# A change to a kernel

A Trainium2 kernel in Tile. Each change is traced through the code before it is run; then its result is given, and at the end why.

## The inputs

From the reference program:

~~~python
D_MODEL = 1024
BATCH = 1
SEQ = 256
DEPTH = 2
GRID_W = 64
CTX_LEN = 256
N_EVEN = (DEPTH + 1) // 2
N_ODD = DEPTH // 2
EPS = 1e-6
CHUNK = 64
HA = 8
DKA = 64
DVA = 64
WA = HA * DVA
HB = 8
PB = 64
D_INNER = HB * PB
N_GROUPS = 2
D_STATE = 128
CONV_W = 5
XBC_DIM = D_INNER + 2 * N_GROUPS * D_STATE
REC_SPLITS = (HA * DKA, HA * DKA, HA * DKA, WA, WA, D_INNER, D_INNER, N_GROUPS * D_STATE, N_GROUPS * D_STATE, HB, HB)
IN_COLS = 3 * HA * DKA + 2 * WA + 2 * D_INNER + 2 * N_GROUPS * D_STATE + 2 * HB
H_C = 8
NOPE = 128
ROPE = 64
VH = 128
Q_LORA = 384
KV_LORA = 256
ROPE_THETA = 10000.0
Q_BLOCK = 128
ATTN_SCALE = 1.0 / math.sqrt(NOPE + ROPE)
N_EXPERTS = 16
EXPERT_FF = 1024
CAP_FACTOR = 2
DEPTH_2 = 1
D_MIX = D_MODEL
GDN_HEADS = 4
GDN_DK = 128
GDN_DV = 128
GDN_CONV = 5
GDN_CHUNK = 64
GDN_QK_W = GDN_HEADS * GDN_DK
GDN_V_W = GDN_HEADS * GDN_DV
GDN_COLS = 2 * GDN_QK_W + 2 * GDN_V_W + 4 * GDN_HEADS
RWKV_HEADS = 8
RWKV_HD = 64
RWKV_W = RWKV_HEADS * RWKV_HD
def setup_inputs(seed=0):
    out = dict(first_inputs(seed))
    for name, value in second_inputs(seed + 1).items():
        if name != "x":
            out[name + "_2"] = value
    return out
def setup_inputs(seed=0):
    import zlib
    import numpy as np
    out = dict(_drawn_inputs(seed))
    spreads = {}
    factors = {'norm_mix': 5.152,
     'norm_ffn': 4.665,
     'norm_out': 2.689,
     'conv_b': 6.129,
     'lb_gamma': 8.0,
     'd_skip': 11.329,
     'hgrn_norm': 8.0,
     'mamba_norm': 7.495,
     'q_norm': 8.0,
     'kv_norm': 8.0,
     'w_kr': 3.249,
     'c_ctx_2': 55.752,
     'ada_b_2': 2.876,
     'norm1_g_2': 8.0,
     'gdn_a_log_2': 13.451,
     'gdn_norm_w_2': 64.0,
     'rwkv_w2_2': 64.0,
     'rwkv_a0_2': 8.0,
     'rwkv_a2_2': 5.002,
     'rwkv_k_k_2': 64.0,
     'rwkv_k_a_2': 8.0,
     'rwkv_gn_w_2': 64.0,
     'rwkv_gn_b_2': 64.0,
     'norm2_g_2': 46.192,
     'final_norm_g_2': 7.611,
     'ctx_2': 8.0,
     'gdn_dt_bias_2': 7.291,
     'rwkv_w0_2': 8.0,
     'peer_w_query_2': 5.198,
     'peer_sub_keys_2': 5.165,
     'peer_down_2': 6.387,
     'peer_up_2': 5.219}
    for name, (base, spread) in spreads.items():
        noise = np.random.default_rng([zlib.crc32(name.encode()), seed]).standard_normal(out[name].shape)
        drawn = base * np.exp(spread * noise) if base else spread * noise
        out[name] = jnp.asarray(drawn.astype(out[name].dtype))
    for name, factor in factors.items():
        out[name] = (out[name] * factor).astype(out[name].dtype)
    return out
~~~

## The kernel

This version passes the check below. Parts that the changes do not touch are left out, as marked.

~~~python
import itertools
import math
from contextlib import ExitStack
import numpy as np
import concourse.bass as bass
from concourse import mybir
F32 = mybir.dt.float32
I32 = mybir.dt.int32
U32 = mybir.dt.uint32
AF = mybir.ActivationFunctionType
OP = mybir.AluOpType
AX = mybir.AxisListType
PSUM = bass.MemoryType.PSUM
BIG = 1.0e30
D = 1024
NCH = 8
# ... lines 17 to 40 left out
    same = (part // 64) == (free // 64)
# ... lines 42 to 82 left out
    for n, _ in COL_ITEMS:
# ... lines 84 to 125 left out
class Net:
    def __init__(self, nc, tc, es, a, out, probe=None):
        self.nc, self.tc, self.es, self.a, self.out = nc, tc, es, a, out
# ... lines 129 to 133 left out
        self.sm = es.enter_context(tc.tile_pool(name="small", bufs=2))
        self.pp = es.enter_context(tc.tile_pool(name="psum", bufs=1, space=PSUM))
    def ps(self, tag="ps"):
        return self.pp.tile([128, 512], F32, name=tag, tag=tag, bufs={"ps": 4, "acc": 4}[tag])
    def ev(self, out, in_, scale=None):
        self.n_ev += 1
        if self.n_ev % 2:
            if scale is None:
                self.nc.scalar.copy(out, in_)
            else:
                self.nc.scalar.mul(out, in_, scale)
        elif scale is None:
            self.nc.vector.tensor_copy(out, in_)
        else:
            self.nc.vector.tensor_scalar(out, in_, scale, None, OP.mult)
    def tr(self, out, in_):
        k = in_.shape[0]
        self.nc.tensor.transpose(out, in_, self.c("ident")[0:k, 0:k])
    def mm(self, out, lhsT, rhs, start, stop, **kw):
        self.nc.tensor.matmul(out, lhsT, rhs, start=start, stop=stop, **kw)
# ... lines 154 to 166 left out
    def small(self, shape, name, dtype=F32, bufs=2):
        return self.sm.tile(shape, dtype, name=name, tag=name, bufs=bufs)
# ... lines 169 to 176 left out
        for _ in range(3):
# ... lines 178 to 222 left out
    def open_ring(self, es, n):
        ring = (self.pool(es, "ring"), n)
        self.rings.append(ring)
        es.callback(self.rings.remove, ring)
        self.turn = 0
    def wtile(self):
        t = self.turn % sum(n for _, n in self.rings)
        self.turn += 1
        for pool, n in self.rings:
            if t < n:
                return pool.tile([128, 2048], F32, name="w", tag="w", bufs=n)
            t -= n
    def load(self, out, in_):
        self.nc.sync.dma_start(out, in_)
    def load2(self, out, in_):
        self.nc.gpsimd.dma_start(out, in_)
    def row_bcast(self, pool, name, src, n):
        t = pool.tile([128, n], F32, name=name)
        self.load(t, bass.AP(tensor=src.tensor, offset=src.offset, ap=[[0, 128], [1, n]]))
        return t
    def moe(self, layer, xs, A, B, rows, right=False, spare=0):
        nc, tc, a = self.nc, self.tc, self.a
        ns = len(xs)
        M = 32 * ns
        G = 128 // M
        Wg = D // G
        ncf = Wg // 128
        with ExitStack() as es:
            if spare:
                self.open_ring(es, spare)
            X = self.pool(es, f"moe{layer}", right)
            qcol = X.tile([128, 2, ns, 4], F32, name="qcol")
            P = self.pool(es, f"moer{layer}", right)
            wr = P.tile([128, 8, 16], F32, name="wr")
            self.load(wr, a["w_router"][layer].rearrange("(k p) e -> p k e", p=128))
            flat = [t for st in (xs[::-1]) for t in st]
            strm = [s for s in reversed(range(ns)) for _ in range(2)]
# ... lines 260 to 266 stand in the diff
            nr = 16 * ns
            work = self.wtile()
            lg = work[0:16, 0:512]
            self.ev(lg[:, 0:128 * nt], p[0:16, 0:128 * nt])
            p = self.ps("acc")
            sm = P.tile([128, 2, ns, 16], F32, name="sm")
            for t in range(nt):
                self.tr(p[:, 16 * t:16 * t + 16], lg[:, 128 * t:128 * t + 128])
            for s in range(ns):
                t = 2 * (ns - 1 - s)
                nc.vector.tensor_copy(sm[:, :, s], p[:, 16 * t:16 * t + 32].rearrange("p (i e) -> p i e", e=16))
            red = P.tile([128, 2, ns, 1], F32, name="red")
            def wide(x):
                return x.to_broadcast([128, 2, ns, 16])
            nc.vector.tensor_reduce(red, sm, AX.X, OP.max)
# ... lines 282 to 286 left out
            p = self.ps("acc")
# ... lines 288 to 307 left out
                p = self.ps("acc")
# ... lines 309 to 311 left out
            p = self.ps("acc")
# ... lines 313 to 318 left out
            def gather(g):
                xg = X.tile([128, 8, 4, ns, 32], F32, name="xg", tag="xg", bufs=2)
                for s in range(ns):
                    for c4 in range(2):
                        p = self.ps("acc")
                        for q in range(4):
                            k = 4 * c4 + q
                            for i in range(2):
                                self.mm(p[:, 128 * q:128 * q + 128], xh[2 * (ns - 1 - s) + i][:, 128 * k:128 * k + 128],
                                        hot[s][i][:, 128 * g:128 * g + 128], i == 0, i == 1)
                        for q in range(4):
                            k = 4 * c4 + q
                            src = p[:, 128 * q:128 * q + 128].rearrange("p (e k) -> p e k", k=32)
                            sc, sh = A[:, c4, q, s:s + 1], B[:, c4, q, s:s + 1]
                            if q % 2:
                                nc.scalar.activation(xg[:, k, :, s], src, AF.Identity, bias=sh, scale=sc)
                            else:
                                nc.vector.tensor_scalar(xg[:, k, :, s], src, sc, sh, OP.mult, OP.add)
                return xg
            P = self.pool(es, f"moee{layer}", right)
            xg = gather(0)
            m5 = [self.gate_bcast(P, rows, 5, s, f"m5_{s}", "acc") for s in range(ns)]
            for g in range(4):
                y = [P.tile([128, D], F32, name=f"y{s}", tag=f"y{s}", bufs=1) for s in range(ns)]
                for el in range(4):
                    e = 4 * g + el
                    gp, up = self.ps("acc"), self.ps("acc")
                    for k2 in range(4):
                        wt = []
                        for n in ("w_gate", "w_up"):
                            t = self.wtile()
                            v = t.rearrange("p (k n) -> p k n", k=2)
                            self.load(v, a[n][layer, e, 256 * k2:256 * k2 + 256].rearrange("(k p) n -> p k n", p=128))
                            wt.append(v)
                        for k in range(2):
                            kk = 2 * k2 + k
                            for acc, v in ((gp, wt[0]), (up, wt[1])):
                                for j in range(G):
                                    self.mm(acc[M * j:M * j + M, 0:Wg], xg[:, kk, el].rearrange("p s k -> p (s k)"),
                                            v[:, k, Wg * j:Wg * j + Wg], kk == 0, kk == 7, tile_position=(0, M * j))
                    hid = P.tile([128, Wg], F32, name="hid", tag="hid", bufs=1)
                    nc.scalar.activation(hid, gp[:, 0:Wg], AF.Tanh, scale=0.5)
                    nc.vector.scalar_tensor_tensor(hid, hid, 1.0, gp[:, 0:Wg], OP.add, OP.mult)
                    nc.vector.scalar_tensor_tensor(hid, up[:, 0:Wg], 0.5, hid, OP.mult, OP.mult)
                    p = self.ps("acc")
                    for q in range(ncf):
                        self.tr(p[:, 128 * q:128 * q + 128], hid[:, 128 * q:128 * q + 128])
                    hidT = P.tile([128, ncf, 128], F32, name="hidT", tag="hidT", bufs=2)
                    nc.scalar.copy(hidT.rearrange("p q n -> p (q n)"), p[:, 0:Wg])
                    yp = self.ps("acc")
                    for f2 in range(4):
                        t = self.wtile()
                        v = t.rearrange("p (k n) -> p k n", k=2)
                        self.load(v, a["w_down"][layer, e, 256 * f2:256 * f2 + 256].rearrange("(k p) n -> p k n", p=128))
                        for k in range(2):
                            jf, q = divmod(2 * f2 + k, ncf)
# ... lines 375 to 386 left out
                for s in range(ns):
# ... lines 388 to 390 left out
                    for i in range(2):
                        for half in range(2):
                            p = self.ps("acc")
                            hc = slice(512 * half, 512 * half + 512)
                            self.mm(p, back[:, 128 * i:128 * i + 128], y[s][:, hc], True, True)
                            nc.vector.tensor_tensor(xs[s][i][:, hc], xs[s][i][:, hc], p, OP.add)
    def rope(self, pool, out, x, i, H):
        v = self.nc.vector
        def tab(n):
            t = self.c(n)[:, 32 * i:32 * i + 32].rearrange("p (o a f) -> p o a f", o=1, a=2)
            return t.to_broadcast([128, H, 2, 16])
        t = pool.tile([128, H, 2, 16], F32, name="ropet", tag="ropet", bufs=1)
        x1, x2, o1, o2 = x[:, :, :, 0], x[:, :, :, 1], out[:, :, :, 0], out[:, :, :, 1]
        v.tensor_tensor(o1, x1, tab("cos"), OP.mult)
        v.tensor_tensor(t, x2, tab("sin"), OP.mult)
        v.tensor_tensor(o1, o1, t, OP.subtract)
        v.tensor_tensor(o2, x2, tab("cos"), OP.mult)
        v.tensor_tensor(t, x1, tab("sin"), OP.mult)
        v.tensor_tensor(o2, o2, t, OP.add)
    def mla(self, xs, xctx, A, B, rows, fill):
        nc, tc, a = self.nc, self.tc, self.a
        scale = 1.0 / math.sqrt(192.0)
        with ExitStack() as es:
            X = es.enter_context(tc.tile_pool(name="mla", bufs=1))
# ... lines 415 to 421 stand in the diff
                wkr = self.wtile()[:, 0:512].rearrange("p (k n) -> p k n", k=8)
                self.load(wkr, a["w_kr"].rearrange("(k p) n -> p k n", p=128))
                wdq = []
                for g in range(2):
                    t = self.wtile()[:, 0:1536].rearrange("p (k n) -> p k n", k=4)
                    self.load(t, a["w_dq"][512 * g:512 * g + 512].rearrange("(k p) n -> p k n", p=128))
                    wdq.append(t)
                ckv = P.tile([128, 4, 256], F32, name="ckv")
                cq = P.tile([128, 2, 384], F32, name="cq")
# ... lines 431 to 449 stand in the diff
                rk = self.rsqrt(ss[:, 0:4], 4, 1.0 / 256, 1e-6)
                rq = self.rsqrt(ss[:, 4:6], 2, 1.0 / 384, 1e-6)
                for i in range(4):
# ... lines 453 to 458 stand in the diff
                        self.tr(p[:, 128 * i:128 * i + 128], ckv[:, i, 128 * c:128 * c + 128])
                    self.ev(ckvT[:, c], p, self.col("kv_norm")[:, c:c + 1])
                for c in range(3):
                    p = self.ps()
# ... lines 463 to 490 stand in the diff
                    self.load(t, a["w_ukv"][128 * c:128 * c + 128])
                    wukv.append(t)
                knT = X.tile([128, 8, 512], F32, name="knT")
                v = X.tile([128, 4, D], F32, name="v")
                for h in range(8):
# ... lines 496 to 498 left out
                    self.ev(knT[:, h], p)
                for i in range(4):
                    for g in range(2):
                        p = self.ps()
                        for c in range(2):
# ... lines 504 to 514 stand in the diff
                    for j in range(2):
# ... lines 516 to 567 stand in the diff
                for g in range(4):
                    t = self.wtile()
                    self.load(t.rearrange("p (k n) -> p k n", k=2), wo[g])
                    ws.append(t)
                for i in range(2):
                    for half in range(2):
                        p = self.ps("acc")
                        hc = slice(512 * half, 512 * half + 512)
                        for k in range(8):
                            self.mm(p, oT[:, k, 128 * i:128 * i + 128],
                                    ws[k // 2][:, 1024 * (k % 2) + 512 * half:1024 * (k % 2) + 512 * half + 512], k == 0, k == 7)
                        self.gated_add(xs[i][:, hc], p, m2[:, hc])
# ... lines 580 to 608 left out
    def scratch(self):
        return self.scr.tile([128, 1024], F32, name="scr", tag="scr", bufs=self.scr_n)
# ... lines 611 to 614 left out
    def dmajor2(self, hT, c0, n=256):
# ... lines 616 to 621 left out
    def heads_T(self, dst, src, gain=None):
# ... lines 623 to 655 left out
    def gdn(self, hT, S, ctx, out, es):
        nc, tc = self.nc, self.tc
        nt, nu, nf = (2, 2, 2) if ctx else (2, 3, 4)
        banks = [self.ps, self.ps if ctx else lambda: self.ps("acc")]
        if True:
# ... lines 661 to 665 left out
            G = P.tile([128, 2, 2, 4], F32, name="G")
# ... lines 667 to 669 left out
            def gates():
# ... lines 671 to 674 left out
                raw = self.scratch()[0:16, 0:256]
# ... lines 676 to 763 left out
            def inputs():
                order = [("k", 0), ("k", 1)] + ([] if ctx else [("q", 0), ("q", 1)]) + [("v", 0), ("v", 1)]
                turned, last = [], None
                for n, g in order:
# ... lines 768 to 773 left out
                    turned = []
# ... lines 775 to 789 left out
            def tile(name, shape=(128, 512), b=nt):
                return P.tile(list(shape), F32, name=name, tag=name, bufs=b)
# ... lines 792 to 962 left out
    def rwkv_in(self, hT, ctx, P, T):
        nc, a = self.nc, self.a
        base = 2064
        R = {}
        def tile(name, shape=(128, 512)):
            R[name] = P.tile(list(shape), F32, name="r" + name)
            return R[name]
# ... lines 970 to 1008 left out
    def rwkv(self, R, S, ctx, out, es):
        nc, a = self.nc, self.a
        nt, nu, nf = (2, 2, 2) if ctx else (2, 3, 4)
        banks = [self.ps, self.ps if ctx else lambda: self.ps("acc")]
        w2, a2 = R["w2"], R["a2"]
        kT, kkT, v_t, lx, rT = R["kT"], R["kkT"], R["v"], R["lora"], R.get("rT")
        if True:
            P = self.pool(es, "rwkv")
            def tile(name, shape=(128, 512), b=1):
                return P.tile(list(shape), F32, name=name, tag=name, bufs=b)
# ... lines 1019 to 1034 left out
            def front(d, i, g):
# ... lines 1036 to 1040 left out
                def lowrank(w, x, half, t):
                    p = ps()
                    t = pairs(t)
                    for j in range(2):
# ... lines 1045 to 1048 left out
                        nc.scalar.activation(t[:, j], p[:, 128 * j:128 * j + 128], AF.Tanh, scale=0.5,
                                             bias=half[:, 4 * d + q:4 * d + q + 1])
# ... lines 1051 to 1164 left out
            for d in range(2):
                for g in range(2):
                    if ctx:
                        free[d][g].append(self.sp2.tile([128, 2, 128], F32, name=f"rS{d}{g}"))
# ... lines 1169 to 1230 left out
            else:
                before, now = [], [x + (u,) for x, u in zip(units[0], (yield from beside(*[front(*x) for x in units[0]])))]
                for after in units[1:] + [[]]:
                    got = yield from beside(*[run(*x) for x in before], *[back(*x) for x in now], *[front(*x) for x in after])
                    before, now = now, [x + (u,) for x, u in zip(after, got[-2:])]
            yield from beside(*[run(*x) for x in before])
            if not ctx:
# ... lines 1238 to 1254 left out
                nc.vector.tensor_reduce(mean, out.rearrange("p i (h n) -> p (i h) n", h=8), AX.X, OP.add)
# ... lines 1256 to 1268 left out
                    nc.vector.tensor_tensor(out[:, i], out[:, i], gate[:, i], OP.mult)
        return S
# ... lines 1271 to 1277 stand in the diff
            P = self.pool(es, "peer")
            def tile(name, shape, dtype=F32, bufs=2):
                return P.tile(shape, dtype, name=name, tag=name, bufs=bufs)
            wq = a["peer_w_query_2"].rearrange("(k p) n -> p k n", p=128)
            def query(hd):
                w = self.wtile().rearrange("p (k n) -> p k n", k=8)
                self.load(w, wq[:, :, 256 * hd:256 * hd + 256])
                return w
            keys = P.tile([128, 16, 128], F32, name="pkeys")
            self.load(keys.rearrange("p h k -> p (h k)"), a["peer_keys_t"])
            first = query(0)
            hT = P.tile([128, 8, 256], F32, name="phT")
            h = [P.tile([128, D], F32, name=f"ph{i}") for i in range(2)]
            idx = P.tile([128, 2, 128], U32, name="pidx")
            gate = P.tile([128, 2, 128], F32, name="pgate")
            iota16 = self.c("iota")[:, 0:16].rearrange("p (a r) -> p a r", a=1).to_broadcast([128, 16, 16])
            def modulate(i):
                self.norm_T([x[i]], [128 * i], mod["Affn"], mod["Bffn"], [0], hT, [h[i]])
            def back(i):
                for g in range(2):
                    p = self.ps()
                    for q in range(4):
                        self.tr(p[:, 128 * q:128 * q + 128], hT[:, 4 * g + q, 128 * i:128 * i + 128])
                    self.ev(h[i][:, 512 * g:512 * g + 512], p)
            def rows(v):
# ... lines 1303 to 1305 left out
            def pick(w, hd, tiles=(0, 1)):
# ... lines 1307 to 1353 left out
            def use(i, hd):
# ... lines 1355 to 1361 left out
                nc.vector.tensor_tensor(act, act, gate[:, i, 16 * hd:16 * hd + 16], OP.mult)
                for r in range(16):
                    n = 16 * hd + r
                    row = self.gather(P, a["peer_up_2"], idx[:, i, n:n + 1])
                    if hd == 7 and r % 2:
# ... lines 1367 to 1374 left out
                        self.mm(y[i][half], dg, row[:, 512 * half:512 * half + 512], n == 0, n == 126)
            before()
            before()
            modulate(0)
            before()
            pick(first, 0, [0])
            back(0)
            modulate(1)
            y = [[self.ps("acc") for _ in range(2)] for _ in range(2)]
            rest = P.tile([128, D], F32, name="prest")
            use(0, 0)
            pick(first, 0, [1])
            back(1)
            g5 = self.gate_bcast(P, mod["rows"], 5, 0, "g5")
            for hd in range(1, 8):
                pick(query(hd), hd)
                use(0, hd)
            for i in range(2):
                if i:
                    for hd in range(8):
                        use(1, hd)
# ... lines 1396 to 1414 left out
    def row_norm(self, pool, xs, gain, outs):
        nc = self.nc
        ss = self.sumsq(xs, D, "n")
        rs = self.rsqrt(ss, len(xs), 1.0 / D, 1e-6)
        for i, x in enumerate(xs):
            nc.vector.scalar_tensor_tensor(outs[i], x, rs[:, i:i + 1], gain, OP.mult, OP.mult)
    def pool(self, es, name, right=False):
        side = bass.opposite_side(self.tc.default_side) if right else self.tc.default_side
        return es.enter_context(self.tc.tile_pool(name=name, bufs=1, side=side))
    def run(self):
# ... lines 1425 to 1432 left out
        with ExitStack() as es:
            self.open_ring(es, 4)
            B = self.pool(es, "mods0")
# ... lines 1436 to 1439 left out
            first = self.mods(B, cond, a["w_mod"][0], a["b_mod"][0], 0, nm[:, 0:8], nf[:, 0:8])
# ... lines 1441 to 1448 left out
            def fill():
                next(more, None)
            def begin(t):
                drain(more)
                X = self.pool(lat, "xl", True)
                self.X2 = self.pool(lat, "mods2", True)
                C = self.pool(late, "xc", True)
                for i in range(4):
                    x.append((C if i < 2 else X).tile([128, D], F32, name=f"x{i}"))
                    self.load(x[i], a["ctx" if i < 2 else "x"][128 * (i % 2):128 * (i % 2) + 128])
                for s in range(2):
                    for hf in range(2):
                        r = 32 * hf + s
                        q = self.ps()
                        self.mm(q, self.c("ident")[:, r:r + 1].to_broadcast([128, 128]), m["rows"][:, 0], True, True)
                        self.ev(t[:, 1024 * s + 512 * hf:1024 * s + 512 * hf + 512], q)
                x.append(t)
# ... lines 1466 to 1468 left out
            self.mixer0(hT, begin, finish, fill)
            xc, xl = x[0:2], x[2:4]
            for i in range(2):
                self.probe(f"xl_mix0_{i}", xl[i])
            self.moe(0, [xl, xc], m["Affn"], m["Bffn"], m["rows"], spare=5)
            for i in range(2):
                self.probe(f"xl_ffn0_{i}", xl[i])
            cond2 = self.cond(self.X2, "c_2", "c_ctx_2", "2")
# ... lines 1477 to 1483 stand in the diff
                self.probe(f"xl_mix1_{i}", xl[i])
            drain(ada)
        late.close()
        self.second(xl, m, self.mod[2])
        lat.close()
    def second(self, xl, m, m2):
        tc, a = self.tc, self.a
        with ExitStack() as es0:
            self.hp = self.pool(es0, "hT")
            self.scr = self.pool(es0, "scratch")
            self.scr_n = 3
            states = ExitStack()
            self.sp2 = self.pool(states, "states", True)
            self.open_consts(self.sp2, "cst2")
            with ExitStack() as es:
                self.open_ring(es, 4)
                H = self.pool(es, "hc")
                hc = H.tile([128, 8, 256], F32, name="hc", tag="hc")
                with tc.tile_pool(name="nc2", bufs=1) as P:
                    xs = [P.tile([128, D], F32, name=f"xc2_{i}") for i in range(2)]
                    for i in range(2):
                        self.load(xs[i], a["ctx_2"][128 * i:128 * i + 128])
                    self.norm_T(xs, [0, 128], m2["Amix"], m2["Bmix"], [1, 1], hc, xs)
# ... lines 1507 to 1509 left out
                with ExitStack() as es2:
                    R = alone(self.rwkv_in(hc, True, P, self.pool(es2, "rwkv_t")))
# ... lines 1512 to 1516 left out
            if True:
# ... lines 1518 to 1521 left out
                with tc.tile_pool(name="nl2", bufs=1) as P:
                    gain = self.row_bcast(P, "no", a["norm_out"], D)
                    self.row_norm(P, xl, gain, xl)
                    xh = [P.tile([128, D], F32, name=f"xh{i}") for i in range(2)]
                    self.norm_T(xl, [0, 128], m2["Amix"], m2["Bmix"], [0, 0], hT, xh)
                with ExitStack() as es:
                    P = self.pool(es, "rwkv_in")
                    with ExitStack() as es2:
                        _, R = together(self.gdn(hT, Sg, False, og, es2), self.rwkv_in(hT, False, P, None))
                    alone(self.rwkv(R, Sr, False, orr, es))
                states.close()
                P = self.pool(es0, "wo2")
                mixT = self.hT(256)
                self.heads_T(mixT[:, 0:4], og, self.col("gdn_norm_w_2"))
                self.heads_T(mixT[:, 4:8], orr)
                g2 = self.gate_bcast(P, m2["rows"], 2, 0, "g2")
                wo = []
                for k in range(8):
                    w = self.scratch() if k < self.scr_n else P.tile([128, D], F32, name=f"wo2_{k}")
                    self.load(w, a["w_out_2"][128 * k:128 * k + 128])
                    wo.append(w)
                def out_proj():
                    for i in range(2):
                        for half in range(2):
                            acc = self.ps("acc")
                            hc = slice(512 * half, 512 * half + 512)
                            for k in range(8):
                                self.mm(acc, mixT[:, k, 128 * i:128 * i + 128], wo[k][:, hc], k == 0, k == 7)
                            self.gated_add(xl[i][:, hc], acc, g2[:, hc])
                            if i + half == 1:
                                yield
                    yield
                steps = out_proj()
                self.open_ring(es0, 3)
                gain = self.row_bcast(P, "fg", a["final_norm_g_2"], D)
                def finish(i):
                    self.row_norm(P, [xl[i]], gain, [xl[i]])
                    self.load(self.out[128 * i:128 * i + 128], xl[i])
                self.peer(xl, m2, lambda: next(steps), finish)
    def setup(self):
        nc, a = self.nc, self.a
        self.colp = self.cp.tile([128, COL_N], F32, name="colp")
        self.load(self.colp, a["colp"])
        self.open_consts(self.cp, "cst")
        self.rowp = self.row_bcast(self.cp, "rowp", a["rowp"], ROW_N)
# ... lines 1567 to 1571 left out
    def hT(self, n=512):
        return self.hp.tile([128, 8, n], F32, name="hT", tag="hT")
# ... lines 1574 to 1583 left out
    def mods(self, pool, cond, w, b, name, g_mix, g_ffn):
# ... lines 1585 to 1587 left out
        out = self.mod[name] = {"rows": pool.tile([128, 2, 512], F32, name=f"rows_{name}")}
# ... lines 1589 to 1594 left out
        def scale(dst, t, v, gain):
# ... lines 1596 to 1599 left out
            acc = self.ps("acc")
# ... lines 1601 to 1611 left out
            rb = out["rows"][:, bank - 1] if bank else self.mp.tile([128, 512], F32, name="row0", tag="row0", bufs=1)
# ... lines 1613 to 1624 left out
    def gate_bcast(self, pool, rows, v, stream, name, tag="ps"):
        t = pool.tile([128, D], F32, name=name, tag=name, bufs=1)
        for half in range(2):
            r = 32 * ((v % 2) * 2 + half) + stream
            p = self.ps(tag)
            self.mm(p, self.c("ident")[:, r:r + 1].to_broadcast([128, 128]), rows[:, v // 2 - 1], True, True)
            self.ev(t[:, 512 * half:512 * half + 512], p)
        return t
# ... lines 1633 to 1638 left out
    def norm_T(self, xs, cols, A, B, streams, hT, xh, tag="ps"):
        nc = self.nc
        ss = self.sumsq(xs, D, "n")
        rs = self.rsqrt(ss, len(xs), 1.0 / D, 1e-6)
        for i, x in enumerate(xs):
            nc.vector.tensor_scalar(xh[i], x, rs[:, i:i + 1], None, OP.mult)
        for k in range(NCH):
            p = self.ps(tag)
            for i in range(len(xs)):
                self.tr(p[:, 128 * i:128 * i + 128], xh[i][:, 128 * k:128 * k + 128])
            j, q = divmod(k, 4)
            i = 0
            while i < len(xs):
                n = 1
                while i + n < len(xs) and streams[i + n] == streams[i] and cols[i + n] == cols[i] + 128 * n:
                    n += 1
                s = streams[i]
                o = hT[:, k, cols[i]:cols[i] + 128 * n]
                src = p[:, 128 * i:128 * (i + n)]
                self.n_ev += 1
                if self.n_ev % 2:
                    nc.scalar.activation(o, src, AF.Identity, bias=B[:, j, q, s:s + 1], scale=A[:, j, q, s:s + 1])
                else:
                    nc.vector.tensor_scalar(o, src, A[:, j, q, s:s + 1], B[:, j, q, s:s + 1], OP.mult, OP.add)
                i += n
    def norm0(self, hT):
        with self.tc.tile_pool(name="n0", bufs=1) as P:
            xs = [P.tile([128, D], F32, name=f"x0_{i}") for i in range(4)]
# ... lines 1667 to 1689 left out
    def block_sums(self, b, d, tot, rst4, rows=slice(0, 128)):
# ... lines 1691 to 1697 left out
        dst, src = (slice(0, 3), slice(1, 4)) if d else (slice(1, 4), slice(0, 3))
        shape = [b4.shape[0], b4.shape[1], 3, 16]
        v.tensor_tensor(b4[:, :, dst], b4[:, :, dst], t4[:, :, src].to_broadcast(shape), OP.add)
    def mixer0(self, hT, begin, finish, fill):
        nc, tc = self.nc, self.tc
        w = self.a["w_in"].rearrange("(k p) n -> p k n", p=128)
        with ExitStack() as es:
# ... lines 1705 to 1782 left out
            def linear(G, d, b, kk):
# ... lines 1784 to 1791 left out
                def tile(n, bufs=2):
                    return G.pool.tile([128, 4, 128], F32, name=n, tag=n, bufs=bufs)
# ... lines 1794 to 1813 left out
                for n, t in enumerate(order):
# ... lines 1815 to 1838 left out
                    o = self.ps("acc")
                    for m, c in enumerate((0, 1) if d == 0 else (1, 0)):
                        first = n == 0 and m == 0
# ... lines 1842 to 1899 left out
                def turned(q, dst):
                    t = self.ps()
                    for i in range(4):
                        self.tr(t[:, 128 * i:128 * i + 128], dst[:, 128 * i:128 * i + 128])
                    t = t.rearrange("p (i n) -> p i n", n=128)
                    self.ev(xm[0][:, :, 128 * q:128 * q + 128] if q < 4 else bm[0][:, :, 128 * (q - 4):128 * (q - 4) + 128], t)
# ... lines 1906 to 1908 left out
            with tc.tile_pool(name="m0g", bufs=1) as G:
# ... lines 1910 to 1938 left out
                raw = G.tile([16, 512], F32, name="raw")
# ... lines 1940 to 2021 left out
                    y = [self.ps("acc") for _ in range(2)]
# ... lines 2023 to 2132 left out
                def turned(src, k, st, gain):
                    p = self.ps()
                    for i in range(2):
                        for j in range(2):
                            self.tr(p[:, 256 * j + 128 * i:256 * j + 128 * i + 128],
                                    src[:, 2 * st + i, 128 * (k + j):128 * (k + j) + 128])
                    for j in range(2):
                        self.ev(mixT[:, gain[1] + k + j, 256 * st:256 * st + 256], p[:, 256 * j:256 * j + 256],
                                self.col(gain[0])[:, k + j:k + j + 1])
# ... lines 2142 to 2183 left out
            with tc.tile_pool(name="m0s", bufs=1) as G:
# ... lines 2185 to 2199 left out
~~~

## The check

Each version is built for the chip and then run in the instruction-level simulator with its race detector on. The run must end, and the outputs must be finite and agree with the reference within bounds. A version can fail by a data race, a semaphore race, a deadlock, NaN or inf, wrong values, a read of memory that it has not written, or a refusal by the build. The simulator fills memory that was never written with NaN and refuses most reads of bytes that still belong to an earlier tile. Tile gives a tile its slot at its first write; tiles of one tag take their slots in the order in which the code first writes them, while other ready work may be reordered; a deadlock over slots is found when the kernel is built.

## Change 1, to the kernel above

~~~diff
--- before.py
+++ after.py
@@ -260,7 +260,8 @@
             nt = len(flat)
             xh = [P.tile([128, D], F32, name=f"xh{i}") for i in range(nt)]
             hT = self.hT(256 * ns)
-            self.norm_T(flat, [128 * i for i in range(nt)], A, B, strm, hT, xh, "acc")
+            for i in range(0, nt, 2):
+                self.norm_T(flat[i:i + 2], [128 * i, 128 * i + 128], A, B, strm[i:i + 2], hT, xh[i:i + 2], "acc")
             p = self.ps("acc")
             for k in range(NCH):
                 self.mm(p[0:16, 0:128 * nt], wr[:, k], hT[:, k, 0:128 * nt], k == 0, k == NCH - 1)
@@ -415,7 +416,8 @@
             hT = self.hT()
             with tc.tile_pool(name="mlan", bufs=1) as P:
                 xh = [P.tile([128, D], F32, name=f"xh{i}") for i in range(4)]
-                self.norm_T(xctx + xs, [0, 128, 256, 384], A, B, [1, 1, 0, 0], hT, xh)
+                self.norm_T(xs, [256, 384], A, B, [0, 0], hT, xh[2:4])
+                self.norm_T(xctx, [0, 128], A, B, [1, 1], hT, xh[0:2])
             with tc.tile_pool(name="mlap", bufs=1) as P:
                 wdkv = self.wtile().rearrange("p (k n) -> p k n", k=8)
                 self.load(wdkv, a["w_dkv"].rearrange("(k p) n -> p k n", p=128))
@@ -431,19 +433,17 @@
                 ckvT = P.tile([128, 2, 512], F32, name="ckvT")
                 cqT = P.tile([128, 3, 256], F32, name="cqT")
                 ss = P.tile([128, 6], F32, name="ss6")
-                raw = []
-                for i in range(4):
+                raw = [(ckv[:, i], 256) for i in range(4)] + [(cq[:, i], 384) for i in range(2)]
+                for i in (2, 3, 0, 1):
                     p = self.ps()
                     for k in range(NCH):
                         self.mm(p[:, 0:256], hT[:, k, 128 * i:128 * i + 128], wdkv[:, k], k == 0, k == NCH - 1)
                     self.ev(ckv[:, i], p[:, 0:256])
-                    raw.append((ckv[:, i], 256))
                 for i in range(2):
                     p = self.ps()
                     for k in range(NCH):
                         self.mm(p[:, 0:384], hT[:, k, 256 + 128 * i:384 + 128 * i], wdq[k // 4][:, k % 4], k == 0, k == NCH - 1)
                     self.ev(cq[:, i], p[:, 0:384])
-                    raw.append((cq[:, i], 384))
                 for j, (t, n) in enumerate(raw):
                     junk = self.jk.tile([128, D], mybir.dt.bfloat16, name="junk", tag="junk", bufs=1)
                     nc.scalar.activation(junk[:, 0:n], t, AF.Square, accum_out=ss[:, j:j + 1])
@@ -453,6 +453,14 @@
                     nc.vector.tensor_scalar(ckv[:, i], ckv[:, i], rk[:, i:i + 1], None, OP.mult)
                 for i in range(2):
                     nc.vector.tensor_scalar(cq[:, i], cq[:, i], rq[:, i:i + 1], None, OP.mult)
+                krT = X.tile([128, 512], F32, name="krT")
+                p = self.ps()
+                for k in range(NCH):
+                    self.mm(p[0:64], wkr[:, k], hT[:, k], k == 0, k == NCH - 1)
+                kl = P.tile([64, 256], F32, name="kl")
+                nc.vector.tensor_copy(kl, p[0:64, 256:512])
+                nc.vector.tensor_copy(krT[0:64, 0:256], p[0:64, 0:256])
+                nc.scalar.copy(krT[64:128, 0:256], p[0:64, 0:256])
                 for c in range(2):
                     p = self.ps()
                     for i in range(4):
@@ -463,28 +471,36 @@
                     for i in range(2):
                         self.tr(p[:, 128 * i:128 * i + 128], cq[:, i, 128 * c:128 * c + 128])
                     self.ev(cqT[:, c], p[:, 0:256], self.col("q_norm")[:, c:c + 1])
-                krT = X.tile([128, 512], F32, name="krT")
-                p = self.ps()
-                for k in range(NCH):
-                    self.mm(p[0:64], wkr[:, k], hT[:, k], k == 0, k == NCH - 1)
-                kl = P.tile([64, 256], F32, name="kl")
-                nc.vector.tensor_copy(kl, p[0:64, 256:512])
-                nc.vector.tensor_copy(krT[0:64, 0:256], p[0:64, 0:256])
-                nc.scalar.copy(krT[64:128, 0:256], p[0:64, 0:256])
                 p = self.ps()
                 for i in range(2):
                     self.tr(p[:, 64 * i:64 * i + 64], kl[:, 128 * i:128 * i + 128])
                 kt = P.tile([128, 2, 64], F32, name="kt")
                 nc.vector.tensor_copy(kt, p[:, 0:128].rearrange("p (i n) -> p i n", i=2))
+                wuq = []
+                for c in range(3):
+                    t = self.wtile()[:, 0:1536]
+                    self.load(t, a["w_uq"][128 * c:128 * c + 128])
+                    wuq.append(t)
+                qrx = X.tile([128, 4, 2, 256], F32, name="qrx")
+                nc.gpsimd.memset(qrx, 0.0)
+                qo = []
+                for i in range(2):
+                    p = self.ps()
+                    for c in range(3):
+                        wr = wuq[c].rearrange("p (h n) -> p h n", h=8)[:, :, 128:192]
+                        self.mm(p.rearrange("p (h n) -> p h n", h=8), cqT[:, c, 128 * i:128 * i + 128], wr, c == 0, c == 2)
+                    qr = P.tile([128, 512], F32, name="qr", tag="qr", bufs=1)
+                    self.ev(qr, p)
+                    qo.append(P.tile([128, 512], F32, name=f"qo{i}"))
+                    def five8(x):
+                        return x.rearrange("p (h a e f) -> p h a e f", h=8, a=2, e=2)
+                    self.rope(P, five8(qo[i]), five8(qr), i, 8)
                 kro = P.tile([128, 2, 2, 64], F32, name="kro")
-                p = self.ps()
                 for i in range(2):
                     def five(x):
                         return x.rearrange("p (h a e f) -> p h a e f", h=1, a=2, e=2)
                     self.rope(P, five(kro[:, i, 0]), five(kt[:, i]), i, 1)
                     nc.vector.tensor_copy(kro[:, i, 1], kro[:, i, 0])
-                    self.tr(p[:, 128 * i:128 * i + 128], kro[:, i].rearrange("p e n -> p (e n)"))
-                nc.vector.tensor_copy(krT[:, 256:512], p[:, 0:256])
                 wukv = []
                 for c in range(2):
                     t = self.wtile()
@@ -504,11 +520,6 @@
                             wv = wukv[c].rearrange("p (h e n) -> p h e n", h=8, e=2)[:, 4 * g:4 * g + 4, 1]
                             self.mm(p.rearrange("p (h n) -> p h n", h=4), ckvT[:, c, 128 * i:128 * i + 128], wv, c == 0, c == 1)
                         self.ev(v[:, i, 512 * g:512 * g + 512], p)
-                wuq = []
-                for c in range(3):
-                    t = self.wtile()[:, 0:1536]
-                    self.load(t, a["w_uq"][128 * c:128 * c + 128])
-                    wuq.append(t)
                 qnT = X.tile([128, 8, 256], F32, name="qnT")
                 for h in range(0, 8, 2):
                     p = self.ps()
@@ -516,52 +527,58 @@
                         for c in range(3):
                             self.mm(p[:, 256 * j:256 * j + 256], wuq[c][:, 192 * (h + j):192 * (h + j) + 128], cqT[:, c], c == 0, c == 2)
                     self.ev(qnT[:, h:h + 2], p.rearrange("p (j n) -> p j n", j=2))
-                qrx = X.tile([128, 4, 2, 256], F32, name="qrx")
-                nc.gpsimd.memset(qrx, 0.0)
+                p = self.ps()
+                for i in range(2):
+                    self.tr(p[:, 128 * i:128 * i + 128], kro[:, i].rearrange("p e n -> p (e n)"))
+                nc.vector.tensor_copy(krT[:, 256:512], p[:, 0:256])
                 for i in range(2):
                     p = self.ps()
-                    for c in range(3):
-                        wr = wuq[c].rearrange("p (h n) -> p h n", h=8)[:, :, 128:192]
-                        self.mm(p.rearrange("p (h n) -> p h n", h=8), cqT[:, c, 128 * i:128 * i + 128], wr, c == 0, c == 2)
-                    qr = P.tile([128, 512], F32, name="qr", tag="qr", bufs=1)
-                    self.ev(qr, p)
-                    qo = P.tile([128, 512], F32, name="qo", tag="qo", bufs=1)
-                    def five8(x):
-                        return x.rearrange("p (h a e f) -> p h a e f", h=8, a=2, e=2)
-                    self.rope(P, five8(qo), five8(qr), i, 8)
-                    p = self.ps()
                     for q in range(4):
-                        self.tr(p[:, 128 * q:128 * q + 128], qo[:, 128 * q:128 * q + 128])
+                        self.tr(p[:, 128 * q:128 * q + 128], qo[i][:, 128 * q:128 * q + 128])
                     pv = p.rearrange("p (q n) -> p q n", q=4)
                     for hh in range(2):
                         r = slice(64 * hh, 64 * hh + 64)
                         self.ev(qrx[r, :, hh, 128 * i:128 * i + 128], pv[r])
             with tc.tile_pool(name="mlas", bufs=1) as P:
                 oT = P.tile([128, 8, 256], F32, name="oT")
-                for h in range(8):
-                    pt = P.tile([128, 4, 256], F32, name="pt", tag="pt", bufs=2)
-                    for i in range(2):
-                        p = self.ps()
-                        c = slice(128 * i, 128 * i + 128)
-                        self.mm(p, qnT[:, h, c], knT[:, h], True, False)
-                        self.mm(p, qrx[:, h // 2, h % 2, c], krT, False, True)
-                        mx = P.tile([128, 2], F32, name="mx", tag="mx", bufs=4)
-                        nc.vector.tensor_reduce(mx[:, 0:1], p, AX.X, OP.max)
-                        nc.vector.tensor_scalar(mx[:, 0:1], mx[:, 0:1], -scale, None, OP.mult)
-                        e = P.tile([128, 512], F32, name="e", tag="e", bufs=3)
-                        nc.scalar.activation(e, p, AF.Exp, bias=mx[:, 0:1], scale=scale, accum_out=mx[:, 1:2])
-                        nc.vector.reciprocal(mx[:, 1:2], mx[:, 1:2])
-                        nc.vector.tensor_scalar(e, e, mx[:, 1:2], None, OP.mult)
-                        p = self.ps()
-                        for q in range(4):
-                            self.tr(p[:, 128 * q:128 * q + 128], e[:, 128 * q:128 * q + 128])
-                        self.ev(pt[:, :, c], p.rearrange("p (q n) -> p q n", q=4))
+                def weights(h, i):
+                    p = self.ps()
+                    c = slice(128 * i, 128 * i + 128)
+                    self.mm(p, qnT[:, h, c], knT[:, h], True, False)
+                    self.mm(p, qrx[:, h // 2, h % 2, c], krT, False, True)
+                    mx = P.tile([128, 2], F32, name="mx", tag="mx", bufs=4)
+                    nc.vector.tensor_reduce(mx[:, 0:1], p, AX.X, OP.max)
+                    nc.vector.tensor_scalar(mx[:, 0:1], mx[:, 0:1], -scale, None, OP.mult)
+                    e = P.tile([128, 512], F32, name="e", tag="e", bufs=3)
+                    nc.scalar.activation(e, p, AF.Exp, bias=mx[:, 0:1], scale=scale, accum_out=mx[:, 1:2])
+                    nc.vector.reciprocal(mx[:, 1:2], mx[:, 1:2])
+                    nc.vector.tensor_scalar(e, e, mx[:, 1:2], None, OP.mult)
+                    return e
+                def turned(e, pt, i):
+                    p = self.ps()
+                    for q in range(4):
+                        self.tr(p[:, 128 * q:128 * q + 128], e[:, 128 * q:128 * q + 128])
+                    self.ev(pt[:, :, 128 * i:128 * i + 128], p.rearrange("p (q n) -> p q n", q=4))
+                def read(h, pt):
                     p = self.ps("acc")
                     for q in range(4):
                         self.mm(p[:, 0:256], v[:, q, 128 * h:128 * h + 128], pt[:, q], q == 0, q == 3)
                     self.ev(oT[:, h], p[:, 0:256])
-                    if h % 2:
-                        fill()
+                held, full = None, None
+                for n in range(17):
+                    h, i = divmod(n, 2)
+                    now = (weights(h, i), h, i) if n < 16 else None
+                    fill()
+                    if held:
+                        e, ph, pi = held
+                        if pi == 0:
+                            pt = P.tile([128, 4, 256], F32, name="pt", tag="pt", bufs=2)
+                        turned(e, pt, pi)
+                        if full:
+                            read(*full)
+                        full = (ph, pt) if pi else None
+                    held = now
+                read(*full)
                 m2 = self.gate_bcast(P, rows, 2, 0, "m2")
                 wo = a["w_o"].rearrange("(g k p) n -> g p k n", p=128, k=2)
                 ws = []
@@ -1271,7 +1288,7 @@
     def gated_add(self, x, p, gate):
         t = self.jk.tile([128, 512], F32, name="gadd", tag="gadd", bufs=1)
         self.nc.vector.tensor_tensor(t, p, gate, OP.mult)
-        self.nc.gpsimd.tensor_tensor(x, x, t, OP.add)
+        self.nc.vector.tensor_tensor(x, x, t, OP.add)
     def peer(self, x, mod, before, finish):
         nc, a = self.nc, self.a
         with ExitStack() as es:
@@ -1477,7 +1494,7 @@
             ada = self.mods(self.X2, cond2, a["ada_w_2"], a["ada_b_2"], 2, self.col("norm1_g_2"), self.col("norm2_g_2"))
             m = self.mod[1]
             def ada_fill():
-                for _ in range(8):
+                for _ in range(2):
                     next(ada, None)
             self.mla(xl, xc, m["Amix"], m["Bmix"], m["rows"], ada_fill)
             for i in range(2):
~~~

### Trace

1. The diff, in order.
   - `moe`: one `norm_T` over `nt` tiles becomes one call per pair, PSUM tag "acc".
   - `mla` norm: one call becomes two (latent columns 256..511, then context 0..255), tag "ps".
   - `raw` is built up front; the `ckv` loop order becomes 2, 3, 0, 1.
   - The `krT`/`kl` block moves ahead of the `ckvT` transposes.
   - The `wuq` loads (three `wtile()`), `qrx`, the rope-query matmuls, `qr` and `qo{i}` move ahead of the `wukv` loads; the `kro` transposes move after `qnT`.
   - Softmax loop: 17 trips of `weights`/`turned`/`read`, with `fill()` on each.
   - `gated_add`: the add goes from gpsimd to vector. `ada_fill`: 8 steps become 2.

2. `moe` split. With ns=2, `strm` is [1,1,0,0]. Trip i=0 takes columns 0 and 128, stream 1; trip i=2 takes columns 256 and 384, stream 0. Every hT column for all 8 k is written once, and each `xh` pair is written in its own call before its transposes. Each "acc" tile now fills 256 columns and reads only those. The router matmul reads 0:512 after both calls. Closed.

3. `mla` norm. `xs` goes to columns 256 and 384 with `xh[2:4]`, `xctx` to 0 and 128 with `xh[0:2]`. Streams 0 and 1 match the old list. All four quarters of hT are written; the `ckv` read at i=2 needs 256..383, from the first call. Closed.

4. `raw` and `ss`. The list holds ckv 0..3, then cq 0..1, so `ss[:, 0:4]` and `ss[:, 4:6]` keep their meaning whatever order the evacuations take. The squares are coded after all six writes. Closed.

5. `krT` block. It reads `wkr` and hT, both written earlier. `kl` and `krT[.., 0:256]` are written here, and `krT[:, 256:512]` later from `kro`, before `weights` reads `krT`. The evacuations are vector and scalar reads of one PSUM tile; Tile orders same-bank accesses within a tile. Closed.

6. Ring count. Does the moved `wuq` fit the weight ring? `run` has `self.open_ring(es, 4)`; the `spare=5` ring of `moe` is opened on that function's own `es` and leaves `self.rings` at its exit; `mla` opens none in its printed opening. So tag "w" has 4 slots. The `ws` list later in `mla` holds exactly four tiles live, which agrees with 4.
   - Old order: wdkv, wkr, wdq0, wdq1, wukv0, wukv1, wuq0, wuq1, wuq2. The ninth tile takes the slot of wukv0, whose last reader is the `v` loop, coded before the `wuq` loads. No cycle.
   - New order: wdkv, wkr, wdq0, wdq1, wuq0, wuq1, wuq2, wukv0, wukv1.
   The first four are released by the ckv, krT and cq matmuls, all coded earlier, so wuq0..2 and wukv0 get slots. wukv1 needs a fifth.

7. Who frees a slot for wukv1? The live tiles are wuq0, wuq1, wuq2 and wukv0. Each wuq tile is read by the rope-query matmuls, and again by `wuq[c][:, 192 * (h + j):192 * (h + j) + 128]` in the `qnT` loop, which the diff leaves after `knT` and `v`. wukv0 is read throughout `v` as `wukv[c]`, c=0. A tile is released only after all its accessors. So the load of wukv1 waits either on the `qnT` matmuls or on the `v` matmuls with c=0.

8. Could the scheduler run `qnT` first, since it depends on neither `knT` nor `v`? Its operands `wuq` and `cqT` are ready, and ready work may be reordered. But its output is `p = self.ps()`, tag "ps", 4 slots, and tiles of one tag get their first write in code order. Ahead of it in that tag stand the eight `v` tiles (i in 0..3, g in 0..1).
   - v(0,0): matmul c=0 with wukv0 may issue and takes a slot; c=1 needs wukv1 and cannot run, so the evacuation `self.ev(v[:, i, ...], p)` cannot run and the slot stays held.
   - v(0,1), v(1,0), v(1,1): the same, and four slots are held.
   - v(2,0): no slot. `qnT`'s h=0 tile is behind it and cannot be written.
   The first lines of the `knT` loop (496 to 498) are left out. If they draw from "ps" too and use both halves, the stall comes earlier; the `v` loop alone is enough.

9. The alternative exit: can wukv0 be freed? Its last reader is v(3,1) with c=0, which also needs a fifth "ps" slot and beyond. Not reachable. The cycle is: wukv1's load, waiting on a wuq release, waiting on `qnT`, waiting on a "ps" slot, waiting on the `v` evacuations, waiting on wukv1's load. It does not depend on timing.

10. Rope queries. `qo0` and `qo1` have separate names, so both survive until their transposes; `qr` has one buffer, read by `rope` before the next write. The memset of `qrx` runs on gpsimd over SBUF, which that engine may write, and precedes the two half-partition evacuations in code. `kro` waits in SBUF under its own name. No fault here.

11. Softmax pipeline. n=0: weights(0,0), nothing held. n=1: weights(0,1), a new `pt`, turned i=0. n=2: weights(1,0), turned i=1, full=(0,pt). n=3: a second `pt`, turned for head 1, then `read(0)`. n=15: turned (7,0), `read(6)`, full None. n=16: turned (7,1), full=(7,pt); the closing `read` handles head 7. Two `pt`, three `e` and four `mx` cover the live ones. `fill` runs 17×2=34 steps against 4×8=32. The slots hold here.

12. `gated_add` on vector reads PSUM only in its first op; the add is SBUF with SBUF, legal, and Tile supplies the wait between them.

13. Weighing: only steps 6 to 9 leave something open, and it is met on every schedule: five weight tiles that must coexist in four slots, with the release tied behind the PSUM tag order. The forecast is a deadlock over slots, found when the kernel is built. What could overturn it is a second ring opened in lines left out, which no printed line suggests.

Verdict before the run: it deadlocks (chance of passing: 6 in 100).

### Result

The version deadlocked.

~~~text
DeadlockException: Deadlock detected!
Tile exq8_12036 (needed by I-12037, InstTensorScalarPtr from kernel.py::194) is waiting for a slot of tag 'exq8' (without tag= or offset=, a tile's tag is its name) of pool 'small' (bufs=1); all of that tag's slots are held by exq8_6114.
Tile exi8_12044 (needed by I-12046, InstTensorCopy from kernel.py::199) is waiting for a slot of tag 'exi8' (without tag= or offset=, a tile's tag is its name) of pool 'small' (bufs=1); all of that tag's slots are held by exi8_6122.
Tile w_5212 (needed by I-5213, InstDMACopy from kernel.py::236) is waiting for a slot of tag 'w' (without tag= or offset=, a tile's tag is its name) of pool 'ring' (bufs=4); all of that tag's slots are held by w_5157, w_5159, w_5161, w_5210.
Tile ps_5232 (needed by I-5233, InstMatmult from kernel.py::153) is waiting for a slot of tag 'ps' (without tag= or offset=, a tile's tag is its name) of pool 'psum' (bufs=4); all of that tag's slots are held by ps_5216, ps_5220, ps_5224, ps_5228.
If the tiles on a line above must be live at the same time, raise bufs= for their tag or give some of them another tag.
  line 2212, in kernel: with tile.TileContext(nc) as tc:
~~~

## Trying a fix

Steps 6 to 8 found it. `w_5212` is wukv1; `w_5157`, `w_5159` and `w_5161` are the `wuq` tiles, `w_5210` is wukv0. `ps_5216` to `ps_5228`, four ids apart, are likely `knT` tiles, step 8's earlier stall. The `qnT` reads must precede wukv1's load.

~~~diff
--- before.py
+++ after.py
@@ -502,4 +502,11 @@
                     self.rope(P, five(kro[:, i, 0]), five(kt[:, i]), i, 1)
                     nc.vector.tensor_copy(kro[:, i, 1], kro[:, i, 0])
+                qnT = X.tile([128, 8, 256], F32, name="qnT")
+                for h in range(0, 8, 2):
+                    p = self.ps()
+                    for j in range(2):
+                        for c in range(3):
+                            self.mm(p[:, 256 * j:256 * j + 256], wuq[c][:, 192 * (h + j):192 * (h + j) + 128], cqT[:, c], c == 0, c == 2)
+                    self.ev(qnT[:, h:h + 2], p.rearrange("p (j n) -> p j n", j=2))
                 wukv = []
                 for c in range(2):
@@ -521,11 +528,4 @@
                             self.mm(p.rearrange("p (h n) -> p h n", h=4), ckvT[:, c, 128 * i:128 * i + 128], wv, c == 0, c == 1)
                         self.ev(v[:, i, 512 * g:512 * g + 512], p)
-                qnT = X.tile([128, 8, 256], F32, name="qnT")
-                for h in range(0, 8, 2):
-                    p = self.ps()
-                    for j in range(2):
-                        for c in range(3):
-                            self.mm(p[:, 256 * j:256 * j + 256], wuq[c][:, 192 * (h + j):192 * (h + j) + 128], cqT[:, c], c == 0, c == 2)
-                    self.ev(qnT[:, h:h + 2], p.rearrange("p (j n) -> p j n", j=2))
                 p = self.ps()
                 for i in range(2):
~~~

Every reader of `wuq` is now coded before the `wukv` loads, and the four `qnT` tiles of tag "ps" need only `wuq` and `cqT`. A `wuq` slot therefore comes free for wukv1 with no wait on `knT` or `v`. The patch adds no tile. What remains is what the deadlock may have hidden: a weight tile of `ada` still live when the four `ws` tiles are due. That seems unlikely. Chance of passing: 83 in 100.

The patched version passed the check.

The run confirms that the deadlock is gone and that nothing it hid fails the check; the patched version was not run on a chip. The patch cures the fault. It gives up having `knT` and `v` coded ahead of `qnT`. "must precede wukv1's load" is too strong: drawing `wuq` after `v`, as before the change, serves with four slots too, and a larger weight ring would also serve, if it fits in memory. The naming of the `knT` tiles rests on left-out lines and stays a guess.

## Why change 1 failed

A load that lacks a slot can be issued only if the last reader of some holder can run without that load. Here that reader, `qnT`, shares tag "ps" with tiles coded earlier that cannot be evacuated before the load lands. The rule comes from the code's counts and the check's first-write order within a tag. Before the change `wuq` was drawn after `v`, so no `wukv` load waited for a `wuq` tile.

On a chip. The build stops while the instructions are being ordered, so no program exists and nothing reaches a chip.

The trace in hindsight. The forecast was right. Steps 6 to 9 decided it. Step 8 counts short in "Ahead of it in that tag stand the eight `v` tiles": the ids put the stall likely at the fifth `knT` tile, with the `knT` tiles also ahead, which the step allowed for ("the stall comes earlier"). Step 9's link "waiting on the `v` evacuations" is therefore likely `knT`'s. The result settles the open doubt of step 13, a second ring in `mla`: the holders and the waiting tile all fall in one ring with `bufs=4`, where `wtile` would have sent at least one of five consecutive draws to a second ring. The patched version keeps that one ring and passes, so four slots are enough once `qnT` is coded ahead of the `wukv` loads.

To carry over. When loads from a fixed-size tile ring are moved earlier, count the tiles that must be live together until their last reader, and check whether that reader also needs a tag whose earlier tiles wait on the load that lacks a slot.
